# A change to a kernel

A Trainium2 kernel in raw Bass. Each change is traced through the code before it is run; then its result is given, and at the end why.

## The inputs

From the reference program:

~~~python
D_MODEL = 1024
BATCH = 1
SEQ = 256
DEPTH = 2
N_META = 16
LEAD = 128
HG_WIDTH = 512
HG_HEADS = 4
HG_DK = 128
HG_DV = 128
HG_CHUNK = 64
DA_WIDTH = 512
DA_HEADS = 4
DA_DQK = 64
DA_DV = 128
Q_BLOCK = 128
REL_BUCKETS = 32
REL_MAX_DIST = 128
D_FF_DENSE = 2816
N_EXPERTS = 8
TOP_K = 2
D_FF_EXPERT = 3584
MOE_BLOCK = 128
EPS = 1e-6
NEG = -1e30
LB_MAX = 0.999
MIX_WIDTH = HG_WIDTH + DA_WIDTH
W_IN_COLS = 4 * HG_WIDTH + 2 * (DA_HEADS * 2 * DA_DQK) + DA_HEADS * DA_DV
N_DENSE = (DEPTH + 1) // 2
N_MOE = DEPTH // 2
kernel_name = 'hybrid_hgrn2_diffattn_moe'
_drawn_inputs = setup_inputs
def setup_inputs(seed: int = 0) -> dict:
    key = jax.random.key(seed)
    ks = jax.random.split(key, 20)
    f32 = jnp.float32
    nrm = lambda k, shape, scale: jax.random.normal(k, shape, f32) * scale
    gain = lambda k, shape: 1.0 + 0.02 * jax.random.normal(k, shape, f32)
    return {
        'x': nrm(ks[0], (BATCH, SEQ, D_MODEL), 1.0),
        'meta': nrm(ks[1], (N_META, D_MODEL), 1.0),
        'rel_bias': nrm(ks[2], (REL_BUCKETS, DA_HEADS), 0.5),
        'norm_mix': gain(ks[3], (DEPTH, D_MODEL)),
        'w_in': nrm(ks[4], (DEPTH, D_MODEL, W_IN_COLS), D_MODEL ** -0.5),
        'hg_lb_logits': nrm(ks[5], (DEPTH, HG_WIDTH), 0.5),
        'hg_norm_w': gain(ks[6], (DEPTH, HG_DV)),
        'da_lambda': nrm(ks[7], (DEPTH, 4, DA_DQK), 0.1),
        'da_subln_w': gain(ks[8], (DEPTH, DA_DV)),
        'w_out': nrm(ks[9], (DEPTH, MIX_WIDTH, D_MODEL), MIX_WIDTH ** -0.5),
        'norm_ffn': gain(ks[10], (DEPTH, D_MODEL)),
        'dense_w1': nrm(ks[11], (N_DENSE, D_MODEL, D_FF_DENSE), D_MODEL ** -0.5),
        'dense_w3': nrm(ks[12], (N_DENSE, D_MODEL, D_FF_DENSE), D_MODEL ** -0.5),
        'dense_w2': nrm(ks[13], (N_DENSE, D_FF_DENSE, D_MODEL), D_FF_DENSE ** -0.5),
        'moe_router': nrm(ks[14], (N_MOE, D_MODEL, N_EXPERTS), D_MODEL ** -0.5),
        'moe_w1': nrm(ks[15], (N_MOE, N_EXPERTS, D_MODEL, D_FF_EXPERT), D_MODEL ** -0.5),
        'moe_w3': nrm(ks[16], (N_MOE, N_EXPERTS, D_MODEL, D_FF_EXPERT), D_MODEL ** -0.5),
        'moe_w2': nrm(ks[17], (N_MOE, N_EXPERTS, D_FF_EXPERT, D_MODEL), D_FF_EXPERT ** -0.5),
        'final_norm': gain(ks[18], (D_MODEL,)),
    }
def setup_inputs(seed=0):
    import zlib
    import numpy as np
    out = dict(_drawn_inputs(seed))
    spreads = {}
    factors = {'hg_norm_w': 8.956,
     'final_norm': 24.375,
     'da_subln_w': 3.466,
     'hg_lb_logits': 3.027,
     'norm_ffn': 3.079}
    for name, (base, spread) in spreads.items():
        noise = np.random.default_rng([zlib.crc32(name.encode()), seed]).standard_normal(out[name].shape)
        drawn = base * np.exp(spread * noise) if base else spread * noise
        out[name] = jnp.asarray(drawn.astype(out[name].dtype))
    for name, factor in factors.items():
        out[name] = (out[name] * factor).astype(out[name].dtype)
    return out
~~~

## The kernel

This version passes the check below. Parts that the changes do not touch are left out, as marked.

~~~python
from contextlib import ExitStack
import math
import numpy as np
import concourse.bass as bass
from concourse import mybir
P = 128
D = 1024
DC = D // P
META = 16
SEQ = 256
T = META + SEQ
SEG = [(0, META), (META, P), (META + P, P)]
HEADS = 4
HW = 512
# ... lines 15 to 18 left out
FD = 2816
FC = FD // P
FE = 3584
NE = 8
SL = 512
NS = FE // SL
JC = SL // P
RING = 3
SLOT = 4096
HRING = 14
HSLOT = SLOT // 2
UNIT = 1024
NW = 4
AHEAD = NW - 1
OVER = 3
# ... lines 34 to 60 left out
def general_tasks():
    order = [("vec",), ("rel",)] + [("xT", c) for c in range(DC)]
    for l in (0, 1):
        order.append(("ssq", 2 * l))
        order += [("proj", l, s, j) for s in ORDER1 for j in range(JC)]
        order += [("vt", l, "dv", g) for g in range(3)]
        order += [("proj", l, s, j) for s in ORDER2 for j in range(JC)]
# ... lines 68 to 72 left out
        if l == 0:
            order += [("wo", d) for d in range(DC)]
            order.append(("ssq", 1))
            for i in range(0, FC, JC):
                order += [(k, f) for k in ("g", "u") for f in range(i, min(i + JC, FC))]
# ... lines 78 to 85 left out
def prefix_slots():
    slots = []
    for l in (0, 1):
        slots += [("w_in", (l, s)) for s in ORDER1 + ORDER2]
        slots += [("w_out", (l, half)) for half in (0, 1)]
        if l == 0:
            slots += [(w, i) for i in range(-(-FC // JC)) for w in ("w1", "w3")]
            slots += [("w2", (half, i)) for half in (0, 1) for i in range(3)]
# ... lines 94 to 96 left out
def prefix_units():
# ... lines 98 to 102 left out
    for l in (0, 1):
        for s in ORDER1 + ORDER2:
            units += [(SLOT_OF[("w_in", (l, s))], "cols", j, HW, ("proj", l, s, j)) for j in range(JC)]
        if l == 0:
            units += [(SLOT_OF[("w_out", (0, d // 4))], "cols", d % 4, HW, ("wo", d)) for d in range(DC)]
            for i in range(0, FC, JC):
                n = min(JC, FC - i)
                for k, w in (("g", "w1"), ("u", "w3")):
                    units += [(SLOT_OF[(w, i // JC)], "cols", j, n * P, (k, i + j)) for j in range(n)]
            for half in (0, 1):
                for u in range(FC // 2):
                    units.append((SLOT_OF[("w2", (half, u // 4))], "rows", u % 4, HW,
                                  count() if u < FC // 2 - 1 else ("down", half)))
# ... lines 116 to 121 left out
UNITS, UNITS_COUNTED = prefix_units()
UNIT_OF = {u[4]: n for n, u in enumerate(UNITS)}
LAST_UNIT = {u[0]: n for n, u in enumerate(UNITS)}
def expert_slots():
    order = [("w1", 0), ("w3", 0)]
    for s in range(1, NS):
        order += [("w1", s), ("w3", s), ("w2", s - 1)]
    return order + [("w2", NS - 1)]
EXPERT = expert_slots()
EXPERT_AT = {key: n for n, key in enumerate(EXPERT)}
# ... lines 132 to 137 stand in the diff
def build(nc, A, out):
    with ExitStack() as ctx:
        def sb(name, shape, dt=F32):
            return ctx.enter_context(nc.sbuf_tensor(name, shape, dt))
        def sem(name):
            return ctx.enter_context(nc.semaphore(name))
# ... lines 144 to 163 left out
        W_TILES = HRING // 2 * HSLOT
        W_SPLIT = HRING * HSLOT
        W_HT = W_SPLIT + 2 * NW * UNIT
# ... lines 167 to 169 left out
        W_END = W_BIAS + HEADS * T
        ring = at("ring", 0, [P, HRING * HSLOT])
        tiles = at("tiles", W_TILES, [P, 12 * HEADS * T])
        WH = at("w_hi", W_SPLIT, [P, NW, UNIT], F32R)
        WL = at("w_lo", W_SPLIT + NW * UNIT, [P, NW, UNIT], F32R)
# ... lines 175 to 193 left out
        het_hi = at("expert_hT_hi", W_END + 2 * SL, [P, 2, SL], F32R)
        het_lo = at("expert_hT_lo", W_END + 4 * SL, [P, 2, SL], F32R)
        tabs = at("expert_tables", W_END + 6 * SL, [P, 8 * P + DC * NE])
        scratch = nc.dram_tensor("bias_rows", [HEADS, P, RELW], F32, kind="Internal")
# ... lines 198 to 201 left out
        DQ, DK, DV, HV = heads(0), heads(1), heads(2), heads(3)
        EF, SG, Q, G, K, LF, B, ODA = (heads(i) for i in range(4, 12))
# ... lines 204 to 231 left out
        HTOK, UTOK, UTR, NFW, FNW, YS, JUNK, OUTT = h_tok, u_tok, u_tokT, norm_w, norm_w, y_sb, junk, u_tok
        PH, PG, PT = (tabs[:, 2 * i * P:2 * (i + 1) * P].rearrange("p (t s) -> p t s", t=2) for i in range(3))
        IOTA = tabs[:, 6 * P:7 * P]
        UPPER = tabs[:, 7 * P:8 * P]
        ROUT = tabs[:, 8 * P:8 * P + DC * NE].rearrange("p (c e) -> p c e", c=DC)
# ... lines 237 to 255 left out
        TMPG = cols(208, 8)
        banks = [ctx.enter_context(nc.psum_tensor(f"bank{i}", [P, 512], F32)) for i in range(8)]
        g_full = [sem(f"general_full{i}") for i in range(NGB)]
        g_drained = [sem(f"general_drained{i}") for i in range(NGB)]
        def gbank(task):
            return banks[TURN[task] % NGB]
        def full(eng, task):
            i = TURN[task]
            eng.wait_ge(g_full[i % NGB], i // NGB + 1)
        def drained(eng, task):
            i = TURN[task]
            eng.wait_ge(g_drained[i % NGB], i // NGB + 1)
# ... lines 268 to 270 left out
        half_full = [sem(f"half_slot_full{i}") for i in range(HRING)]
        hi_ready = sem("weights_hi_ready")
        lo_ready = sem("weights_lo_ready")
        unit_done = sem("unit_done")
# ... lines 275 to 283 left out
        def half_slot(g):
            return ring[:, (g % HRING) * HSLOT:(g % HRING + 1) * HSLOT]
        def unit_used(eng, n):
            end = UNITS[n][4]
            if end[0] == "count":
                eng.wait_ge(unit_done, end[1])
            elif end[0] == "down":
                eng.wait_ge(down_full, 4 * end[1] + 4)
            else:
                full(eng, end)
        def unit_source(n):
            slot_n, kind, i, width, _ = UNITS[n]
            if kind == "cols":
# ... lines 297 to 299 left out
        def split(buffer, n, chunks):
            return buffer[:, n % NW, :].rearrange("p (c n) -> p c n", c=chunks)
        def expert_unit_used(eng, n, m):
            kind, s = EXPERT[m // 4]
            if m % 4 < 3:
                eng.wait_ge(unit_done, UNITS_COUNTED + n * COUNTED + 3 * (m // 4) + m % 4 + 1)
            elif kind == "w1":
                eng.wait_ge(G_full[s % 2], n * G_USES[s % 2] + s // 2 + 2)
# ... lines 308 to 314 stand in the diff
            src, chunks = unit_source(n)
            act.wait_ge(slot_full[UNITS[n][0] % RING], 16 * (UNITS[n][0] // RING + 1))
            if n >= NW:
                unit_used(act, n - NW)
            act.copy(split(WH, n, chunks), src).then_inc(hi_ready, 1)
        def split_lo(dve, n):
            if n >= len(UNITS):
                return
            src, chunks = unit_source(n)
            dve.wait_ge(hi_ready, n + 1)
            dve.tensor_tensor(split(WL, n, chunks), src, split(WH, n, chunks).bitcast(F32),
                              ALU.subtract).then_inc(lo_ready, 1)
# ... lines 327 to 382 left out
        U_full = [sem(f"up_full{i}") for i in (0, 1)]
        scatter_added = [sem(f"scatter_added{i}") for i in (0, 1)]
        col_ready = sem("routing_column_ready")
        het_hi_ready = sem("expert_hT_hi_ready")
        he_ready = sem("expert_h_ready")
# ... lines 388 to 394 stand in the diff
        mix_float = sem("mix_float_ready")
        out_ready = sem("out_ready")
        out_written = sem("out_written")
        dve_step = sem("dve_step")
        act_step = sem("act_step")
        pool_step = sem("pool_step")
        def chain(eng, signal):
            count = [0]
            def link(ins):
                count[0] += 1
                ins.then_inc(signal, 1)
                eng.wait_ge(signal, count[0])
# ... lines 407 to 421 left out
        def _(sp):
            sp.dma_start(XTOK, A["x"][0].rearrange("(t p) d -> p t d", p=P)).then_inc(x_in, 16)
            sp.dma_start(MTOK, A["meta"]).then_inc(x_in, 16)
            for n, (kind, i) in enumerate(PREFIX):
                if n >= RING:
                    sp.wait_ge(lo_ready, LAST_UNIT[n - RING] + 1)
                if kind == "w_in":
                    c0 = PROJ[i[1]] * HW
                    src = w_in[i[0]][:, :, c0:c0 + HW]
                elif kind == "w_out":
                    src = w_out[i[0]][:, :, i[1] * HW:(i[1] + 1) * HW]
                elif kind == "w2":
                    src = d2[:, 8 * i[1]:min(8 * i[1] + 8, FC), i[0] * HW:(i[0] + 1) * HW]
                else:
                    src = (d1 if kind == "w1" else d3)[:, :, i * SL:min((i + 1) * SL, FD)]
                dst = slot(n)[:, 0:src.shape[1] * src.shape[2]].rearrange("p (c n) -> p c n", c=src.shape[1])
                sp.dma_start(dst, src).then_inc(slot_full[n % RING], 16)
            def half_load(m, expert):
                kind, s = EXPERT[m // 2]
                if kind == "w2":
                    c = s * JC + (m % 2) * 2
                    sp.dma_start(half_slot(m).rearrange("p (c n) -> p c n", c=2),
                                 e2[expert, :, c:c + 2, :]).then_inc(half_full[m % HRING], 16)
                else:
                    c = (m % 2) * 4
# ... lines 447 to 456 stand in the diff
                elif m == HRING // 2:
                    sp.wait_ge(mix_ready, 16)
# ... lines 459 to 472 stand in the diff
        @block.tensor
        def _(pe):
            def bank_free(task):
                i = TURN[task]
                if i >= NGB:
# ... lines 478 to 502 left out
            def split_products(out, w_first, pairs, start, stop):
                for k, (wh, wl, xh, xl) in enumerate(pairs):
                    for p, (w, x) in enumerate(((wh, xh), (wh, xl), (wl, xh))):
                        i = pe.matmul(out, *((w, x) if w_first else (x, w)), start=start and k == 0 and p == 0,
                                      stop=stop and k == len(pairs) - 1 and p == 2)
                return i
            def product(task):
                n = UNIT_OF[task]
                wh, wl = split(WH, n, DC), split(WL, n, DC)
                bank_free(task)
                pe.wait_ge(lo_ready, n + 1)
                fin(split_products(gbank(task)[:, 0:T], True,
                                   [(wh[:, c, :], wl[:, c, :], XH[:, c, :], XL[:, c, :]) for c in range(DC)],
# ... lines 516 to 518 left out
            def to_tokens(l, name, src, k):
                for g, (t0, tn) in enumerate(SEG):
                    task = ("vt", l, name, g)
                    bank_free(task)
                    for h in range(HEADS):
                        i = pe.transpose(gbank(task)[0:tn, h * P:(h + 1) * P], src[:, h, t0:t0 + tn], ident[:, :])
# ... lines 525 to 528 left out
            for l in (0, 1):
                sum_squares(2 * l)
                pe.wait_ge(u_ready, DC * (2 * l + 1))
                for s in ORDER1:
                    for j in range(JC):
                        project(l, s, j)
                drained(pe, ("proj", l, "dv", JC - 1))
# ... lines 536 to 582 left out
                drained(pe, ("proj", l, "hv", JC - 1))
# ... lines 584 to 638 left out
                for n, c in enumerate((4, 5, 6, 7, 0, 1, 2, 3)):
                    task = ("ms", l, c)
                    pe.wait_ge(mix_sq, 2 * l + (1 if c >= 4 else 2))
                    src = LF if c >= 4 else DQ
# ... lines 643 to 647 left out
                if l == 0:
# ... lines 649 to 658 left out
                    for half in (0, 1):
                        for u in range(FC // 2):
                            n = UNIT_OF[("down", 1)] - (2 - half) * (FC // 2) + 1 + u
                            wh, wl = split(WH, n, 2), split(WL, n, 2)
                            pe.wait_ge(lo_ready, n + 1)
# ... lines 664 to 672 left out
                            if u < FC // 2 - 1:
                                i.then_inc(unit_done, 1)
# ... lines 675 to 684 left out
            for half in (0, 1):
                for t in (0, 1):
                    bank_free(("wo1", half, t))
                for u in range(DC // 2):
                    n = UNIT_OF[("wo1", 1, 1)] - (2 - half) * (DC // 2) + 1 + u
                    wh, wl = split(WH, n, 2), split(WL, n, 2)
                    pe.wait_ge(lo_ready, n + 1)
                    last = u == DC // 2 - 1
                    for t in (0, 1):
                        task = ("wo1", half, t)
                        r = slice(META + t * P, META + (t + 1) * P)
                        i = split_products(gbank(task)[:, :], False,
                                           [(wh[:, k, :], wl[:, k, :], XH[:, 2 * u + k, r], XL[:, 2 * u + k, r])
# ... lines 698 to 700 left out
                    if not last:
                        i.then_inc(unit_done, 1)
# ... lines 703 to 712 left out
            for t in (0, 1):
# ... lines 714 to 717 left out
                for c in range(DC):
                    i = pe.matmul(gbank(task)[:, 0:NE], UTR[:, c, t * P:(t + 1) * P], ROUT[:, c, :],
# ... lines 720 to 724 left out
            fin(pe.matmul(gbank(task)[:, 0:NE], UPPER, MASK[:, 0, :], start=True, stop=True), task)
            for task, first in ((("rank", 1), UPPER), (("cnt",), ones[:, :])):
                bank_free(task)
                pe.matmul(gbank(task)[:, 0:NE], ones[:, :], MASK[:, 0, :], start=True, stop=False)
                fin(pe.matmul(gbank(task)[:, 0:NE], first, MASK[:, 1, :], start=False, stop=True), task)
# ... lines 730 to 732 left out
            def gather(n, wait_banks):
                pe.wait_ge(p_ready, n + 1)
                for b in (0, 1):
                    if wait_banks:
                        pe.wait_ge(G_free[b], n * G_USES[b])
                    for c in range(4):
                        o = banks[b][:, c * P:(c + 1) * P]
# ... lines 740 to 743 left out
            def expert_block(n):
                def unit_in(key, u):
                    m = 4 * EXPERT_AT[key] + u
                    pe.wait_ge(lo_ready, len(UNITS) + n * BLOCK_UNITS + m + 1)
                    return (split(b, len(UNITS) + m, 1 if key[0] == "w2" else 2) for b in (WH, WL))
                def up(kind, s):
                    b = s % 2
                    bank0, fulls = (0, G_full) if kind == "w1" else (2, U_full)
                    if kind == "w1":
                        pe.wait_ge(G_free[b], n * G_USES[b] + s // 2 + 1)
                    elif s >= 2:
                        pe.wait_ge(he_ready, n * NS + s - 1)
                    else:
                        pe.wait_ge(scatter_added[b], 2 * n + 1)
                    for u in range(4):
                        wh, wl = unit_in((kind, s), u)
                        i = split_products(banks[bank0 + b][:, :], False,
                                           [(wh[:, k, :], wl[:, k, :], xg_hi[:, 2 * u + k, :], xg_lo[:, 2 * u + k, :])
                                            for k in (0, 1)], u == 0, u == 3)
                        i.then_inc(unit_done if u < 3 else fulls[b], 1)
                def turn_h(s):
                    pe.wait_ge(he_ready, n * NS + s + 1)
                    if s > 0:
                        pe.wait_ge(heT_ready, n * NS + s)
# ... lines 768 to 784 stand in the diff
                    if s == 0:
                        pe.wait_ge(pg_ready, n + 1)
                        for t in (0, 1):
                            i = pe.transpose(banks[7][:, t * P:(t + 1) * P], PG[:, t, :], ident[:, :])
                        i.then_inc(pT_full, 1)
                    else:
                        turn_h(s - 1)
# ... lines 792 to 808 stand in the diff
            pe.wait_ge(regs_ready, 1)
            over = pe.value_load(regs[0:1, 0:1], min_val=0, max_val=OVER)
            for j in range(OVER):
                with pe.If(over > j):
                    expert_block(NE + j)
# ... lines 814 to 819 stand in the diff
            act.dma_start(VEC[40:42, :], A["hg_norm_w"]).then_inc(vec_in, 16)
            act.dma_start(VEC[42:44, :], A["da_subln_w"]).then_inc(vec_in, 16)
            act.dma_start(REL[0:32, :], A["rel_bias"]).then_inc(vec_in, 16)
            act.dma_start(ONEHOT, A["buckets"]).then_inc(vec_in, 16)
            act.dma_start(ident[:, :], A["ident"]).then_inc(consts_in, 16)
            act.dma_start(MASKF, A["masks"]).then_inc(consts_in, 16)
            act.dma_start(LAMIN, A["da_lambda"].rearrange("l a d -> (l a d)").partition_broadcast(P)).then_inc(lam_in, 16)
            full(act, ("rel",))
            drain(act.copy(RELROW, gbank(("rel",))[0:HEADS, 0:RELW]), ("rel",))
# ... lines 829 to 851 left out
            def halves(k):
                for c in range(DC):
                    act.wait_ge(uf_ready, DC * k + c + 1)
                    act.copy(XH[:, c, :], UF[:, c, :]).then_inc(xh_ready, 1)
            def copy_proj(l, s, dst):
                for j in range(JC):
                    task = ("proj", l, s, j)
                    split_hi(act, UNIT_OF[task] + AHEAD)
                    full(act, task)
                    drain(act.copy(dst[:, j, :], gbank(task)[:, 0:T]), task)
            def copy_vt(l, name, k):
                for g, (t0, tn) in enumerate(SEG):
                    task = ("vt", l, name, g)
                    full(act, task)
                    drain(act.copy(vtok[0:tn, k, g, :], gbank(task)[0:tn, :]), task)
            units0 = 0
            av0 = 0
            for n in range(AHEAD):
                split_hi(act, n)
            for l in (0, 1):
# ... lines 872 to 913 left out
                for i in range(16):
# ... lines 915 to 918 left out
                    if s != "hf":
                        task = ("proj", l, s, j)
                        full(act, task)
                        drain(act.copy(dsts[s][:, j, :], gbank(task)[:, 0:T]), task)
# ... lines 923 to 926 left out
                    if i == 5:
                        drained(act, ("proj", l, "hf", JC - 1))
# ... lines 929 to 946 left out
                for g in (0, 1):
# ... lines 948 to 950 left out
                    drain(act.copy(KTOK[0:tn, g, :], gbank(task)[0:tn, :]), task)
# ... lines 952 to 958 left out
                for g in segs_out(l):
# ... lines 960 to 962 left out
                    drain(act.copy(OHG[:, :, t0:t0 + tn],
# ... lines 964 to 980 left out
                for h in (4, 5, 6, 7, 0, 1, 2, 3):
                    act.wait_ge(mix_float, 8 * l + (h + 4) % 8 + 1)
                    act.copy(XH[:, h, o0:T], (ODA if h >= 4 else OHG)[:, h % 4, o0:T]).then_inc(mh_ready, 1)
                if l == 0:
                    for c in range(DC):
                        split_hi(act, UNIT_OF[("wo", c)] + AHEAD)
# ... lines 987 to 990 left out
                    def act_high(f):
                        drained(act, ("u", f))
                        act.copy(act_hi[:, f, :], ACTF[:, f % 2, :]).then_inc(ah_ready, 1)
                    for i in range(0, FC, JC):
                        n = min(JC, FC - i)
                        for f in range(i, i + n):
                            split_hi(act, UNIT_OF[("g", f)] + AHEAD)
                            task = ("g", f)
                            full(act, task)
                            drain(act.activation(SGF[:, f % JC, :], gbank(task)[:, 0:T], ACT.Silu), task)
# ... lines 1001 to 1006 stand in the diff
                        act.wait_ge(down_drained, c + 1)
                        act.activation(SQ[:, c, :], hT[:, c, :], ACT.Square).then_inc(sq_ready, 1)
            act.wait_ge(mix_ready, 16)
            for t in (0, 1):
                for g in (0, 1):
                    task = ("hTt", t, g)
                    full(act, task)
                    drain(act.copy(HTOK[:, t, g * 512:(g + 1) * 512], gbank(task)[:, :]), task)
            for u in range(DC):
                split_hi(act, UNIT_OF[("wo1", 1, 1)] - DC + 1 + u + AHEAD)
# ... lines 1017 to 1023 left out
            for t in (0, 1):
                for g in (0, 1):
                    task = ("rT", t, g)
                    full(act, task)
                    drain(act.copy(UTR[:, 4 * g:4 * g + 4, t * P:(t + 1) * P],
                                   gbank(task)[:, :].rearrange("p (c t) -> p c t", c=4)), task)
            act.wait_ge(top_ready, 2)
            act.activation(GATE2[:, :, 1], GATE2[:, :, 1], ACT.Exp).then_inc(gate_exp, 1)
            def gather_high(b, n):
                act.wait_ge(G_full[b], n)
                act.copy(xg_hi[:, 4 * b:4 * b + 4, :], banks[b][:, :].rearrange("p (c s) -> p c s", c=4)
# ... lines 1035 to 1065 stand in the diff
                        act.wait_ge(G_full[b], n * G_USES[b] + s // 2 + 2)
                        if s >= 2:
                            act.wait_ge(he_ready, n * NS + s - 1)
                        act.activation(SGE[:, b, :], banks[b][:, :], ACT.Silu).then_inc(G_free[b], 1)
                        if s == 0:
# ... lines 1071 to 1081 stand in the diff
            over = act.value_load(regs[0:1, 0:1], min_val=0, max_val=OVER)
# ... lines 1083 to 1088 stand in the diff
            link(act.activation(RSUM[:, 2:4], RSUM[:, 2:4], ACT.Ln, scale=1.0 / D, bias=eps_t[:, 0:1]))
            act.activation(RSUM[:, 2:4], RSUM[:, 2:4], ACT.Exp, scale=-0.5).then_inc(tok_rstd, 1)
        @block.vector
        def _(dve):
            link = chain(dve, dve_step)
            dve.memset(ones[:, :], 1.0)
# ... lines 1095 to 1104 left out
            dve.tensor_reduce(lamt[:, 0:4], LAMP.rearrange("p (k d) -> p k d", d=64), AX.X, ALU.add).then_inc(lam_ready, 1)
# ... lines 1106 to 1109 left out
            link(dve.tensor_tensor(lbt[:, 1, :], vecT[:, 32:36], vecT[:, 36:40], ALU.subtract))
            dve.tensor_scalar(lbt[:, 1, :], lbt[:, 1, :], -FLOOR, None, ALU.min).then_inc(lam_ready, 1)
            for l in (0, 1):
                e = lamt[:, 4 + 2 * l:6 + 2 * l]
                link(dve.tensor_tensor(lamt[:, 8 + l:9 + l], e[:, 1:2], e[:, 0:1], ALU.subtract))
                link(dve.tensor_scalar(lamt[:, 8 + l:9 + l], lamt[:, 8 + l:9 + l], -lam_init(l), None, ALU.add))
                link(dve.tensor_scalar(subw[:, l:l + 1], vecT[:, 42 + l:43 + l], 1.0 - lam_init(l), None, ALU.mult))
            dve.wait_ge(lam_ready, 4)
            link(dve.tensor_scalar(lbt[:, 1, :], lbt[:, 1, :], 1.0, None, ALU.add))
            link(dve.reciprocal(lbt[:, 1, :], lbt[:, 1, :]))
            link(dve.tensor_scalar(lbt[:, 1, :], lbt[:, 1, :], 0.0, LB_MAX, ALU.max, ALU.min))
            dve.tensor_scalar(omlb[:, 1, :], lbt[:, 1, :], -1.0, 1.0, ALU.mult, ALU.add).then_inc(init_done, 1)
# ... lines 1122 to 1125 left out
            def normed(k, col):
# ... lines 1127 to 1130 left out
                for c in range(DC):
                    dve.wait_ge(xh_ready, DC * k + c + 1)
                    dve.tensor_tensor(XL[:, c, :], UF[:, c, :], XH[:, c, :].bitcast(F32),
                                      ALU.subtract).then_inc(u_ready, 1)
            def softmax_in(l, i):
# ... lines 1136 to 1146 left out
                for c in (0, 1):
                    ins = dve.scalar_tensor_tensor(S2[b][0:qn, c, 0:kn], banks[3 + c][0:qn, 0:kn], 0.125,
                                                   bias[0:qn, h, b0:b0 + kn], ALU.mult, ALU.add)
# ... lines 1150 to 1153 left out
            def softmax_out(l, i):
# ... lines 1155 to 1166 left out
                dve.scalar_tensor_tensor(AA[b][0:qn, 0:kn], S2[b][0:qn, 0, 0:kn], r[:, 0:1], AA[b][0:qn, 0:kn],
                                         ALU.mult, ALU.add).then_inc(a_ready, 1)
            units0 = 0
            lv0 = 0
            for l in (0, 1):
# ... lines 1172 to 1251 left out
                for h in (4, 5, 6, 7, 0, 1, 2, 3):
                    dve.wait_ge(mh_ready, 8 * l + (h + 4) % 8 + 1)
                    dve.tensor_tensor(XL[:, h, o0:T], (ODA if h >= 4 else OHG)[:, h % 4, o0:T],
                                      XH[:, h, o0:T].bitcast(F32), ALU.subtract).then_inc(mix_ready, 1)
                units0 += len(units)
                lv0 += len(levels)
                if l == 0:
                    for d in range(DC):
# ... lines 1260 to 1262 left out
                        drain(dve.tensor_tensor(hT[:, d, :], hT[:, d, :], gbank(task)[:, 0:T], ALU.add), task)
                    drained(dve, ("wo", DC - 1))
                    normed(1, 16)
                    def act_low(f):
                        dve.wait_ge(ah_ready, f + 1)
                        dve.tensor_tensor(act_lo[:, f, :], ACTF[:, f % 2, :], act_hi[:, f, :].bitcast(F32),
                                          ALU.subtract).then_inc(al_ready, 1)
                    for i in range(0, FC, JC):
# ... lines 1271 to 1273 left out
                        for f in range(i, i + n):
# ... lines 1275 to 1280 left out
                            drain(dve.tensor_tensor(ACTF[:, f % 2, :], SGF[:, f % JC, :], gbank(task)[:, 0:T],
                                                    ALU.mult), task)
                            act_low(f)
                    for half in (0, 1):
                        for u in range(FC // 2):
                            split_lo(dve, UNIT_OF[("u", FC - 1)] + 1 + half * (FC // 2) + u + AHEAD)
                        for d in range(4):
                            dve.wait_ge(down_full, 4 * half + d + 1)
                            h = hT[:, 4 * half + d, :]
                            dve.tensor_tensor(h, h, banks[(3 + 4 * half + d) % 8][:, 0:T], ALU.add
                                              ).then_inc(down_drained, 1)
                    dve.wait_ge(down_drained, 8)
            for half in (0, 1):
                for u in range(DC // 2):
                    split_lo(dve, UNIT_OF[("wo1", 1, 1)] - (2 - half) * (DC // 2) + 1 + u + AHEAD)
                for t in (0, 1):
# ... lines 1297 to 1300 left out
                    drain(dve.tensor_tensor(h, h, gbank(task)[:, :], ALU.add), task)
# ... lines 1302 to 1307 left out
            for t in (0, 1):
                task = ("logit", t)
                full(dve, task)
                drain(dve.tensor_copy(LG[:, t, :], gbank(task)[:, 0:NE]), task)
# ... lines 1312 to 1315 left out
                for k in (0, 1):
                    link(dve.tensor_scalar(OH[:, t, k, :], IOTA[:, 0:NE], IDXF[:, t, k:k + 1], None, ALU.is_equal))
                dve.tensor_tensor(MASK[:, t, :], OH[:, t, 0, :], OH[:, t, 1, :], ALU.add).then_inc(mask_ready, 1)
                dve.tensor_tensor(GATE2[:, t, 1:2], MX[:, t, 1:2], MX[:, t, 0:1], ALU.subtract).then_inc(top_ready, 1)
            dve.wait_ge(mask_ready, 2)
            dve.wait_ge(gate_exp, 1)
            link(dve.tensor_scalar(GATE2[:, :, 0], GATE2[:, :, 1], 1.0, None, ALU.add))
# ... lines 1323 to 1325 left out
            for t in (0, 1):
                link(dve.tensor_scalar(TMP8[:, t, :], OH[:, t, 0, :], GATE2[:, t, 0:1], None, ALU.mult))
                link(dve.scalar_tensor_tensor(GX[:, t, 0:NE], OH[:, t, 1, :], GATE2[:, t, 1:2], TMP8[:, t, :],
                                              ALU.mult, ALU.add))
                task = ("rank", t)
                full(dve, task)
                link(dve.tensor_scalar(TMP8[:, t, :], gbank(task)[:, 0:NE], 1.0, None, ALU.add))
                drain(dve.tensor_tensor(TMP8[:, t, :], TMP8[:, t, :], MASK[:, t, :], ALU.mult), task)
                drained(dve, task)
                link(dve.tensor_scalar(RM[:, t, 0:NE], TMP8[:, t, :], -1.0, None, ALU.add))
            full(dve, ("cnt",))
            drain(dve.tensor_scalar(OV, gbank(("cnt",))[:, 0:NE], float(P), None, ALU.is_gt), ("cnt",))
            drained(dve, ("cnt",))
            link(dve.tensor_tensor_scan(CUM, ONE8, OV, 0.0, ALU.mult, ALU.add))
            link(dve.tensor_copy(EID[:, 0:1], CUM[:, 7:8]))
            for j in range(OVER):
                link(dve.tensor_scalar(SEL, CUM, float(j + 1), None, ALU.is_equal))
                link(dve.tensor_tensor(SEL, SEL, OV, ALU.mult))
                link(dve.tensor_tensor(TMPG, SEL, IOTA[:, 0:NE], ALU.mult))
                link(dve.tensor_reduce(EID[:, 1 + j:2 + j], TMPG, AX.X, ALU.add))
                for t in (0, 1):
                    link(dve.tensor_scalar(TMP8[:, t, :], RM[:, t, 0:NE], -float(P), None, ALU.add))
                    link(dve.tensor_tensor(TMP8[:, t, :], TMP8[:, t, :], SEL, ALU.mult))
                    link(dve.tensor_reduce(RM[:, t, NE + j:NE + j + 1], TMP8[:, t, :], AX.X, ALU.add))
# ... lines 1350 to 1355 stand in the diff
                                  xg_hi[:, 4 * b:4 * b + 4, :].bitcast(F32), ALU.subtract).then_inc(G_free[b], 1)
            def onehot(n, step):
                dve.tensor_copy(TMPG[:, 0:2], RM[:, :, n]).then_inc(col_ready, 1)
                dve.wait_ge(col_ready, step)
                for t in (0, 1):
# ... lines 1361 to 1371 stand in the diff
                dve.wait_ge(col_ready, 2 * n + 2)
                for t in (0, 1):
                    ins = dve.tensor_scalar(PG[:, t, :], PH[:, t, :], TMPG[:, 4 + t:5 + t], None, ALU.mult)
                ins.then_inc(pg_ready, 1)
                dve.wait_ge(pg_ready, n + 1)
# ... lines 1377 to 1388 stand in the diff
                                      ALU.subtract).then_inc(heT_ready, 1)
                def product(s):
                    b = s % 2
                    dve.wait_ge(U_full[b], n * U_USES[b] + s // 2 + 1)
                    dve.wait_ge(G_free[b], n * G_USES[b] + s // 2 + 2)
# ... lines 1394 to 1401 stand in the diff
                        low(m + AHEAD)
                        if kind == "w3" and u == 0 and s > 0:
                            turn(s - 1)
                        m += 1
# ... lines 1406 to 1422 stand in the diff
            for j in range(OVER):
                with dve.If(over > j):
                    expert_block(NE + j)
            dve.wait_ge(fnw_in, 16)
            dve.memset(stat[:, 0:1], 0.0).then_inc(tok_sum, 1)
# ... lines 1428 to 1432 left out
        def _(pool):
            link = chain(pool, pool_step)
            pool.wait_ge(init_done, 2)
            for l in (0, 1):
                pool.wait_ge(f_sig, l + 1)
                for h in range(HEADS):
                    ins = pool.tensor_scalar(LF[:, h, :], SG[:, h, :], omlb[:, l, h:h + 1], lbt[:, l, h:h + 1],
                                             ALU.mult, ALU.add)
                ins.then_inc(f_gate, 1)
                full(pool, ("vt", l, "dv", 2))
                drained(pool, ("proj", l, "hq", JC - 1))
# ... lines 1444 to 1448 left out
                for t0, tn in SEG[0:2]:
                    end = B[:, :, t0 + tn - 1:t0 + tn].to_broadcast([P, HEADS, tn])
                    ins = pool.tensor_tensor(KEND[:, :, t0:t0 + tn], end, B[:, :, t0:t0 + tn], ALU.subtract)
                ins.then_inc(kdiff, 1)
                drained(pool, ("proj", l, "hg", JC - 1))
# ... lines 1454 to 1462 left out
                full(pool, ("proj", l, "hv", JC - 1))
# ... lines 1464 to 1466 left out
                def difference(v):
# ... lines 1468 to 1470 left out
                    for half in (0, 1):
                        src = level_part(B, m, half)
                        ref = level_part(B, m, 0)
                        ref = ref[:, :, m - 1:m] if m <= 8 else ref[:, :, :, m - 1:m]
                        ins = pool.tensor_tensor(level_part(DD[v % 2], m, half), src,
                                                 ref.to_broadcast(list(src.shape)), ALU.subtract)
# ... lines 1477 to 1545 left out
~~~

## The check

Each version is built for the chip and then run in the instruction-level simulator with its race detector on. The run must end, and the outputs must be finite and agree with the reference within bounds. A version can fail by a data race, a semaphore race, a deadlock, NaN or inf, wrong values, a read of memory that it has not written, or a refusal by the build. The simulator fills memory that was never written with NaN and refuses most reads of bytes that still belong to an earlier tile.

## Change 1, to the kernel above

~~~diff
--- before.py
+++ after.py
@@ -132,6 +132,7 @@
 BLOCK_HALVES = 2 * len(EXPERT)
 BLOCK_UNITS = 4 * len(EXPERT)
 assert BLOCK_HALVES % HRING == 0 and BLOCK_UNITS % NW == 0
+EARLY = AHEAD // 2 + 1
 COUNTED = 3 * len(EXPERT)
 G_USES = [5, 4]
 U_USES = [6, 5]
@@ -308,7 +309,7 @@
             elif kind == "w3":
                 eng.wait_ge(U_full[s % 2], n * U_USES[s % 2] + s // 2 + 1)
             else:
-                eng.wait_ge(down_done, n * NS + s + 1)
+                eng.wait_ge(down_done, n * NS + s + 2)
         def split_hi(act, n):
             if n >= len(UNITS):
                 return
@@ -388,7 +389,8 @@
         heT_full = sem("expert_hT_full")
         heT_ready = sem("expert_hT_ready")
         down_done = sem("expert_down_done")
-        y_ready = sem("expert_y_ready")
+        y_half_full = sem("expert_y_half_full")
+        y_ready = [sem(f"expert_y_ready{i}") for i in (0, 1)]
         pT_full = sem("scatter_onehot_full")
         pT_ready = sem("scatter_onehot_ready")
         xg_hi_ready = sem("gathered_hi_ready")
@@ -447,10 +449,14 @@
                     sp.dma_start(half_slot(m).rearrange("p (c n) -> p c n", c=4),
                                  (e1 if kind == "w1" else e3)[expert, :, c:c + 4, s * SL:(s + 1) * SL]
                                  ).then_inc(half_full[m % HRING], 16)
-            def block_load(expert, blk):
-                for m in range(BLOCK_HALVES):
-                    sp.wait_ge(lo_ready, len(UNITS) + blk * BLOCK_UNITS + 2 * (m - HRING) + 2)
-                    half_load(m, expert)
+            def load_when_split(m, expert, blk):
+                sp.wait_ge(lo_ready, len(UNITS) + blk * BLOCK_UNITS + 2 * (m - HRING) + 2)
+                half_load(m, expert)
+            def block_load(expert, blk, after):
+                for m in range(EARLY, BLOCK_HALVES):
+                    load_when_split(m, expert, blk)
+                for m in range(EARLY):
+                    load_when_split(m, after, blk + 1)
             for m in range(BLOCK_HALVES):
                 if m < 2 * RING:
                     sp.wait_ge(lo_ready, LAST_UNIT[len(PREFIX) - RING + m // 2] + 1)
@@ -459,14 +465,17 @@
                 elif m >= HRING:
                     sp.wait_ge(lo_ready, len(UNITS) + 2 * (m - HRING) + 2)
                 half_load(m, 0)
-            with sp.Fori(1, NE) as e:
-                block_load(e, e)
+            for m in range(EARLY):
+                load_when_split(m, 1, 1)
+            with sp.Fori(1, NE - 1) as e:
+                block_load(e, e, e + 1)
             sp.wait_ge(regs_ready, 1)
             over = sp.value_load(regs[0:1, 0:1], min_val=0, max_val=OVER)
             eids = [sp.value_load(regs[0:1, 1 + j:2 + j], min_val=0, max_val=NE - 1) for j in range(OVER)]
+            block_load(NE - 1, NE - 1, eids[0])
             for j in range(OVER):
                 with sp.If(over > j):
-                    block_load(eids[j], NE + j)
+                    block_load(eids[j], NE + j, eids[min(j + 1, OVER - 1)])
             sp.wait_ge(out_ready, 1)
             sp.dma_start(out[0].rearrange("(t p) d -> p t d", p=P), OUTT[:, :, :]).then_inc(out_written, 16)
             sp.wait_ge(out_written, 16)
@@ -768,17 +777,26 @@
                     for j in range(JC):
                         i = pe.transpose(banks[4][:, j * P:(j + 1) * P], HE[:, s % 2, j * P:(j + 1) * P], ident[:, :])
                     i.then_inc(heT_full, 1)
+                def down_part(s, j, half):
+                    wh, wl = unit_in(("w2", s), j)
+                    c = slice(j * P, (j + 1) * P)
+                    d = slice(half * 512, (half + 1) * 512)
+                    return split_products(banks[5 + half][:, :], False,
+                                          [(wh[:, 0, d], wl[:, 0, d], het_hi[:, s % 2, c], het_lo[:, s % 2, c])],
+                                          s == 0 and j == 0, s == NS - 1 and j == JC - 1)
                 def down(s):
                     pe.wait_ge(heT_ready, n * NS + s + 1)
                     for j in range(JC):
-                        wh, wl = unit_in(("w2", s), j)
-                        c = slice(j * P, (j + 1) * P)
-                        for half in (0, 1):
-                            d = slice(half * 512, (half + 1) * 512)
-                            i = split_products(banks[5 + half][:, :], False,
-                                               [(wh[:, 0, d], wl[:, 0, d], het_hi[:, s % 2, c], het_lo[:, s % 2, c])],
-                                               s == 0 and j == 0, s == NS - 1 and j == JC - 1)
-                        i.then_inc(unit_done if j < JC - 1 else down_done, 1)
+                        down_part(s, j, 0)
+                        down_part(s, j, 1).then_inc(unit_done if j < JC - 1 else down_done, 1)
+                def down_last():
+                    s = NS - 1
+                    pe.wait_ge(heT_ready, n * NS + s + 1)
+                    for j in range(JC):
+                        i = down_part(s, j, 0)
+                    i.then_inc(y_half_full, 1)
+                    for j in range(JC):
+                        down_part(s, j, 1).then_inc(unit_done if j < JC - 1 else down_done, 1)
                 pe.wait_ge(G_free[1], n * G_USES[1] + 1)
                 for s in range(NS):
                     up("w1", s)
@@ -792,17 +810,17 @@
                     up("w3", s)
                     if s > 0:
                         down(s - 1)
+                turn_h(NS - 1)
                 gather(n + 1, True)
-                turn_h(NS - 1)
-                down(NS - 1)
+                down_last()
                 pe.wait_ge(pT_ready, n + 1)
-                pe.wait_ge(y_ready, 2 * n + 2)
-                for t in (0, 1):
-                    for half in (0, 1):
-                        if t == 1:
-                            pe.wait_ge(scatter_added[half], 2 * n + 2)
-                        pe.matmul(banks[2 + half][:, :], PT[:, t, :], YS[:, half * 512:(half + 1) * 512],
-                                  start=True, stop=True).then_inc(U_full[half], 1)
+                for half in (0, 1):
+                    pe.wait_ge(y_ready[half], n + 1)
+                    for t in (0, 1):
+                        if half == 1:
+                            pe.wait_ge(scatter_added[t], 2 * n + 2)
+                        pe.matmul(banks[2 + t][:, :], PT[:, t, :], YS[:, half * 512:(half + 1) * 512],
+                                  start=True, stop=True).then_inc(U_full[t], 1)
             gather(0, False)
             with pe.Fori(0, NE) as e:
                 expert_block(e)
@@ -814,6 +832,7 @@
         @block.scalar
         def _(act):
             link = chain(act, act_step)
+            act.preload_act_table_set("natural_log_exp_and_others")
             act.dma_start(VEC[0:16, :], A["norm_mix"].rearrange("l (c p) -> (l c) p", p=P)).then_inc(vec_in, 16)
             act.dma_start(VEC[16:32, :], A["norm_ffn"].rearrange("l (c p) -> (l c) p", p=P)).then_inc(vec_in, 16)
             act.dma_start(VEC[32:40, :], A["hg_lb_logits"].rearrange("l (c p) -> (l c) p", p=P)).then_inc(vec_in, 16)
@@ -1001,6 +1020,7 @@
                         for f in range(i, i + n):
                             split_hi(act, UNIT_OF[("u", f)] + AHEAD)
                             act_high(f)
+                    act.preload_act_table_set("natural_log_exp_and_others")
                     for u in range(FC):
                         split_hi(act, UNIT_OF[("u", FC - 1)] + 1 + u + AHEAD)
                     for c in range(DC):
@@ -1035,31 +1055,39 @@
                          ).then_inc(xg_hi_ready, 1)
             for b in (0, 1):
                 gather_high(b, 1)
+            def high_unit(n, m):
+                half = m // 2
+                if m % 2 == 0:
+                    act.wait_ge(half_full[half % HRING],
+                                n * (16 * BLOCK_HALVES // HRING) + 16 * (half // HRING + 1))
+                if m >= NW:
+                    expert_unit_used(act, n, m - NW)
+                elif type(n) is not int or n > 0:
+                    expert_unit_used(act, n - 1, BLOCK_UNITS + m - NW)
+                else:
+                    unit_used(act, len(UNITS) + m - NW)
+                src = half_slot(half)[:, (m % 2) * UNIT:(m % 2 + 1) * UNIT]
+                act.copy(WH[:, (len(UNITS) + m) % NW, :], src).then_inc(hi_ready, 1)
             def expert_block(n):
                 def high(m):
-                    if m >= BLOCK_UNITS:
-                        return
-                    half = m // 2
-                    if m % 2 == 0:
-                        act.wait_ge(half_full[half % HRING],
-                                    n * (16 * BLOCK_HALVES // HRING) + 16 * (half // HRING + 1))
-                    if m >= NW:
-                        expert_unit_used(act, n, m - NW)
-                    src = half_slot(half)[:, (m % 2) * UNIT:(m % 2 + 1) * UNIT]
-                    act.copy(WH[:, (len(UNITS) + m) % NW, :], src).then_inc(hi_ready, 1)
+                    if m < BLOCK_UNITS:
+                        high_unit(n, m)
+                    else:
+                        high_unit(n + 1, m - BLOCK_UNITS)
                 def turn(s):
                     act.wait_ge(heT_full, n * NS + s + 1)
                     if s >= 2:
-                        act.wait_ge(down_done, n * NS + s - 1)
+                        act.wait_ge(down_done, n * NS + s)
                     act.copy(het_hi[:, s % 2, :], banks[4][:, :]).then_inc(het_hi_ready, 1)
-                for m in range(AHEAD):
-                    high(m)
                 m = 0
                 for kind, s in EXPERT:
                     for u in range(4):
                         high(m + AHEAD)
                         if kind == "w3" and u == 0 and s > 0:
                             turn(s - 1)
+                        if (kind, s) == ("w2", NS - 1) and u == 0:
+                            act.wait_ge(y_half_full, n + 1)
+                            act.copy(YS[:, 0:512], banks[5][:, :]).then_inc(y_ready[0], 1)
                         m += 1
                     if kind == "w1":
                         b = s % 2
@@ -1071,11 +1099,12 @@
                             act.wait_ge(pT_full, n + 1)
                             act.copy(PT, banks[7][:, 0:2 * P].rearrange("p (t s) -> p t s", t=2)).then_inc(pT_ready, 1)
                     if (kind, s) == ("w2", NS - 2):
+                        turn(NS - 1)
                         for b in (0, 1):
                             gather_high(b, n * G_USES[b] + G_USES[b] + 1)
-                        turn(NS - 1)
-                act.wait_ge(down_done, n * NS + NS)
-                act.copy(YS[:, 0:512], banks[5][:, :]).then_inc(y_ready, 1)
+            for m in range(AHEAD):
+                high_unit(0, m)
+            act.preload_act_table(ACT.Silu)
             with act.Fori(0, NE) as e:
                 expert_block(e)
             act.wait_ge(regs_ready, 1)
@@ -1083,6 +1112,7 @@
             for j in range(OVER):
                 with act.If(over > j):
                     expert_block(NE + j)
+            act.preload_act_table_set("natural_log_exp_and_others")
             act.wait_ge(tok_sum, 3)
             for t in (0, 1):
                 link(act.activation(JUNK[:, :], HTOK[:, t, :], ACT.Square, accum_out=RSUM[:, 2 + t:3 + t]))
@@ -1350,6 +1380,11 @@
                     link(dve.tensor_tensor(TMP8[:, t, :], GX[:, t, 0:NE], SEL, ALU.mult))
                     link(dve.tensor_reduce(GX[:, t, NE + j:NE + j + 1], TMP8[:, t, :], AX.X, ALU.add))
             dve.tensor_copy(regs[:, 0:4], EID).then_inc(regs_ready, 1)
+            def low_unit(n, m):
+                dve.wait_ge(hi_ready, len(UNITS) + n * BLOCK_UNITS + m + 1)
+                i = (len(UNITS) + m) % NW
+                src = half_slot(m // 2)[:, (m % 2) * UNIT:(m % 2 + 1) * UNIT]
+                dve.tensor_tensor(WL[:, i, :], src, WH[:, i, :].bitcast(F32), ALU.subtract).then_inc(lo_ready, 1)
             def gather_low(b, n):
                 dve.wait_ge(xg_hi_ready, 2 * n + b + 1)
                 dve.tensor_tensor(xg_lo[:, 4 * b:4 * b + 4, :], banks[b][:, :].rearrange("p (c s) -> p c s", c=4),
@@ -1361,11 +1396,12 @@
                     ins = dve.tensor_scalar(PH[:, t, :], IOTA, TMPG[:, t:t + 1], None, ALU.is_equal)
                 ins.then_inc(p_ready, 1)
             dve.wait_ge(regs_ready, 1)
+            for b in (0, 1):
+                dve.memset(TMPG[:, 6 + b:7 + b], 0.0).then_inc(scatter_added[b], 1)
+            dve.memset(TMPG[:, 3:4], 0.0).then_inc(down_done, 1)
             onehot(0, 1)
             for b in (0, 1):
                 gather_low(b, 0)
-            for b in (0, 1):
-                dve.memset(TMPG[:, 6 + b:7 + b], 0.0).then_inc(scatter_added[b], 1)
             def expert_block(n):
                 dve.wait_ge(p_ready, n + 1)
                 dve.tensor_copy(TMPG[:, 4:6], GX[:, :, n]).then_inc(col_ready, 1)
@@ -1377,12 +1413,7 @@
                 dve.wait_ge(G_full[1], n * G_USES[1] + 1)
                 onehot(n + 1, 2 * n + 3)
                 def low(m):
-                    if m >= BLOCK_UNITS:
-                        return
-                    dve.wait_ge(hi_ready, len(UNITS) + n * BLOCK_UNITS + m + 1)
-                    i = (len(UNITS) + m) % NW
-                    src = half_slot(m // 2)[:, (m % 2) * UNIT:(m % 2 + 1) * UNIT]
-                    dve.tensor_tensor(WL[:, i, :], src, WH[:, i, :].bitcast(F32), ALU.subtract).then_inc(lo_ready, 1)
+                    low_unit(n, m)
                 def turn(s):
                     dve.wait_ge(het_hi_ready, n * NS + s + 1)
                     dve.tensor_tensor(het_lo[:, s % 2, :], banks[4][:, :], het_hi[:, s % 2, :].bitcast(F32),
@@ -1394,8 +1425,6 @@
                     if s >= 2:
                         dve.wait_ge(heT_full, n * NS + s - 1)
                     dve.tensor_tensor(HE[:, b, :], SGE[:, b, :], banks[2 + b][:, :], ALU.mult).then_inc(he_ready, 1)
-                for m in range(AHEAD):
-                    low(m)
                 m = 0
                 for kind, s in EXPERT:
                     for u in range(4):
@@ -1406,17 +1435,19 @@
                     if kind == "w3":
                         product(s)
                     if (kind, s) == ("w2", NS - 2):
+                        turn(NS - 1)
                         for b in (0, 1):
                             gather_low(b, n + 1)
-                        turn(NS - 1)
-                dve.wait_ge(down_done, n * NS + NS)
-                dve.tensor_copy(YS[:, 512:1024], banks[6][:, :]).then_inc(y_ready, 1)
-                for t in (0, 1):
-                    for half in (0, 1):
-                        dve.wait_ge(U_full[half], n * U_USES[half] + (5 if half == 0 else 4) + t)
+                dve.wait_ge(down_done, n * NS + NS + 1)
+                dve.tensor_copy(YS[:, 512:1024], banks[6][:, :]).then_inc(y_ready[1], 1)
+                for half in (0, 1):
+                    for t in (0, 1):
+                        dve.wait_ge(U_full[t], n * U_USES[t] + (5 if t == 0 else 4) + half)
                         h = HTOK[:, t, half * 512:(half + 1) * 512]
-                        dve.tensor_tensor(h, h, banks[2 + half][:, :], ALU.add
-                                          ).then_inc(scatter_added[half], 1)
+                        dve.tensor_tensor(h, h, banks[2 + t][:, :], ALU.add
+                                          ).then_inc(scatter_added[t], 1)
+            for m in range(AHEAD):
+                low_unit(0, m)
             with dve.Fori(0, NE) as e:
                 expert_block(e)
             over = dve.value_load(regs[0:1, 0:1], min_val=0, max_val=OVER)
~~~

### Trace

1. Hunks in order.
 - `EARLY = AHEAD // 2 + 1` = 2.
 - `expert_unit_used`: the w2 case waits `down_done` one higher.
 - Semaphores: `y_half_full` is new and `y_ready` becomes two.
 - SP: each block loads halves 2..41 and then halves 0,1 of the next; the loop ends at NE-1, and block 7 follows the `eids` loads.
 - PE: `down` is cut into `down_part`; `down_last` does bank 5 for all j, then bank 6. `turn_h(NS - 1)` moves ahead of `gather`. The scatter runs half outer, t inner, into banks 2+t.
 - ACT: `high_unit` runs over block ends, three units are split before the loop, the YS copy moves, three set preloads and one Silu preload are added.
 - DVE: `low_unit`, a memset of TMPG column 3 that increments `down_done`, memsets moved before `onehot(0, 1)`, `turn(NS-1)` before `gather_low`, scatter loop order.

2. Constants. NS = 7, `EXPERT` has 21 entries, so there are 42 halves and 84 units per block and COUNTED = 63. w1 of s is entry 3s-1, w3 is 3s, w2 of s-1 is 3s+1 (s >= 1). Entry 19 is w2 5 (units 76..79) and entry 20 is w2 6 (units 80..83).

3. Loads. Does an early load overwrite a live ring half? For m=0, blk n+1, the wait is len + (n+1)*84 - 26 = len + n*84 + 58. That means halves 0..28 of block n are split. Half 28 is the previous owner of ring slot 0 (28 % 14 = 0). For m=1 the value is 60, matching half 29. Half 41 waits 56, which is lower, so SP meets them in ascending order. `half_full` rises by 48 per slot per block, and `high_unit(n + 1, 0)` waits (n+1)*48 + 16, the fourth load of slot 0 counted from half 0 of block n. These agree.

4. Which experts? After block 0, halves 0,1 come from expert 1. `Fori(1, NE - 1)` runs e = 1..6 and prefetches 2..7. Then `block_load(NE - 1, NE - 1, eids[0])` completes expert 7 and prefetches for block 8. If `over` is 0, `eids[0]` is a sum over a zero `SEL`, so it is 0, in range. ACT always splits three units of the next block: unit 0 waits half 0 and unit 2 waits half 1. Both stray DMAs are therefore awaited. With over = 3, the last `after` is eids[2], harmless filler for block 11.

5. `down_done` gets increments from two engines. Can a wait be met by the wrong one? The DVE memset comes before `onehot(0, 1)`, whose `p_ready` increment `gather(0, False)` awaits on PE. Every PE increment follows that, so value 1 is the memset alone and down(s) of block n makes n*7 + s + 2. `expert_unit_used` waits s+2, ACT `turn(s)` waits n*7 + s, which is down(s-2), and DVE waits n*7 + 8, which is down(6). All match.

6. First trip of the loop: `high(3)` with register n = 0 calls `expert_unit_used(n - 1, 83)`, giving -7 + 6 + 2 = 1. That waits only for the memset. Is the last prefix unit's WH buffer free by then? DVE reaches the memset after `regs_ready`, behind reads of `logit` banks. Those matmuls follow the wo1 matmuls on PE, and the Trainium skill's tensor page states that matmuls start and complete in program order. The wait thus orders it. Units 0..2 call `unit_used(len - 4 + m)` explicitly.

7. Middle trip, block end. ACT at m=80 does high(83), which waits unit 79, i.e. `down_done` n*7 + 7 from down(5). DVE low(83) follows. PE `down_last` first half needs lo of 80..83 in four buffers (NW = 4), all resident, then `y_half_full` is n+1. ACT copies bank 5 while PE writes bank 6, a different bank. Then high(84) waits unit_done ... + 60 + 1, from `down_part(6, 0, 1)`. PE is already running that without waiting on ACT, so no cycle. High(85) and (86) follow units 81 and 82. In the next trip high(3) waits n*7 + 8 for unit 83. In total unit_done still gains 63.

8. DVE for units 84..86: `half_slot(42)` and `half_slot(43)` wrap to slots 0 and 1, and index (len+m) % 4 agrees with ACT since 84 % 4 = 0. WL reuse is covered through `hi_ready`, which ACT raises only after the PE use.

9. Turn and gather order. PE does turn_h(6), gather(n+1), down_last. ACT does turn(6), gather_high; DVE does turn(6), gather_low. Same order on all three. PE turn_h(6) waits he_ready 7, from product(6), which DVE issues at entry 18, before. ACT turn(6) waits `down_done` n*7 + 6 = down(4), the earlier reader of het buffer 0. In the next block turn(0) reuses buffer 0 after down(6); ACT's high(3) has waited it. Turn(1) reuses buffer 1 after down(5), covered too. Bank 4 for the next turn_h(0) is free since `down_last` waited heT_ready n*7 + 7.

10. YS and banks 5, 6. PE reads YS half 0 after `y_ready[0]` n+1 and half 1 after `y_ready[1]` n+1. Next block's down(0) overwrites banks 5 and 6 after both waits on the PE queue. YS rewrite in block n+1 follows `y_half_full` n+2 or `down_done`, both later on PE than the scatter of n.

11. Scatter. Bank 2 gets 4 ups then two scatters (U_USES 6), bank 3 three ups and two (5). DVE waits 5 + half for t = 0 and 4 + half for t = 1. PE's half 1 waits `scatter_added[t]` 2n+2, i.e. memset plus 2n plus the half 0 add. Next block's up w3 for s<2 waits 2(n+1)+1 = 2n+3, after both adds. First scatter writes: bank 2 was last read by product(6), behind he_ready 7; bank 3 by product(5). Row block t and column `half` pair correctly with `HTOK[:, t, half*512...]`. DVE copies YS half 1 before its adds and PE issues half 0 without it, so neither waits in a ring.

12. PT is rewritten by ACT after `pT_full` n+2, later on PE than scatter n. SGE for s = 0 of the next block: ACT passed heT_full of s = 6, which is behind product(6). `TMPG[:, 3:4]` is within the 8 columns; onehot uses 0:2, gates 4:6, memsets 6:8. The earlier TMPG uses are linked.

13. Overflow: n = 8 is a Python int, so high(3) calls expert_unit_used(7, 83). If the branch is skipped, units 0..2 of block 8 are split and never multiplied; `hi_ready` and `lo_ready` have no later exact count to upset. The early loads touch slots 0 and 1 only, below W_TILES (slot 7). The final phase's addresses are in left-out lines, but JUNK and OUTT already coexisted with loads into those slots during the router phase.

14. Preloads: `preload_act_table_set` and `preload_act_table` change only which set is active. The Trainium skill says a load is normally put before every activation that needs one. How the builder accepts these calls is not visible; nothing shown contradicts it.

15. Forecast: no fault found. The riskiest new access is the first-trip split of unit 3, whose own wait is met by the `down_done` memset after `regs_ready`: the line `dve.memset(TMPG[:, 3:4], 0.0).then_inc(down_done, 1)` before `onehot(0, 1)`. A pass is expected, with small doubt over the preload calls and the negative register term.

Verdict before the run: it passes the check (chance of passing: 84 in 100).

### Result

The version passed the check.

## Why change 1 passed

A near version deadlocked:

~~~text
DeadlockException: Deadlock detected!
simulate(): machine quiescent with 38 timeline(s) still parked — deadlock:
  core 0 I-10266: parked on SemWait { wait: SyncWait { sync_type: semaphore, id: 201, ant_name: Some("expert_y_half_full"), wait_mode: sem_ge_reg, wait_value: None, wait_reg: Some("Activation_tmp_9867") }, receive_overhead_ns: 8 }
  core 0 I-12937: parked on SemWait { wait: SyncWait { sync_type: semaphore, id: 123, ant_name: Some("weights_hi_ready"), wait_mode: sem_ge_reg, wait_value: None, wait_reg: Some("DVE_tmp_12934") }, receive_overhead_ns: 7 }
[cut]
~~~

From that version to this one (the hunks that bear on the fault; 4 others are left out):

~~~diff
--- before.py
+++ after.py
@@ -1086,4 +1086,7 @@
                         if kind == "w3" and u == 0 and s > 0:
                             turn(s - 1)
+                        if (kind, s) == ("w2", NS - 1) and u == 0:
+                            act.wait_ge(y_half_full, n + 1)
+                            act.copy(YS[:, 0:512], banks[5][:, :]).then_inc(y_ready[0], 1)
                         m += 1
                     if kind == "w1":
@@ -1100,6 +1103,4 @@
                         for b in (0, 1):
                             gather_high(b, n * G_USES[b] + G_USES[b] + 1)
-                        act.wait_ge(y_half_full, n + 1)
-                        act.copy(YS[:, 0:512], banks[5][:, :]).then_inc(y_ready[0], 1)
             for m in range(AHEAD):
                 high_unit(0, m)
~~~

The easiest place to break is the end of an expert block. `down_last` runs all four j for bank 5 before `i.then_inc(y_half_full, 1)`, and each `unit_in` waits `lo_ready`, so that increment needs units 80..83 split. ACT splits `AHEAD` = 3 units ahead. Entry 19 (w2 of `NS - 2`) covers m = 76..79 and therefore splits only 79..82; unit 83 is split by `high(m + AHEAD)` at m = 80, the first trip of entry 20.

The near version put `act.wait_ge(y_half_full, n + 1)` at the end of entry 19, before that split. ACT then waits for PE, PE likely for `lo_ready` of unit 83, and DVE for `hi_ready` of unit 83. The message prints two parties: ACT on `expert_y_half_full` (I-10266) and DVE on `weights_hi_ready` (I-12937). PE's wait falls in the cut part.

The passing version waits under `if (kind, s) == ("w2", NS - 1) and u == 0:`, after `high(83)`. That split waits only for unit 79, which ends in `down(5)`, before `down_last` on PE, so no cycle forms. The rule comes from the code: ACT must issue every split that PE needs before the increment ACT waits for.

The trace in hindsight. The forecast was right. Step 7 decided it: it places high(83) at m=80 ahead of the bank 5 copy, notes that the first half of `down_last` needs lo of 80..83, and shows that high(83) waits only for unit 79. Step 13 on JUNK and OUTT rested on left-out lines, and step 14 left open whether the builder accepts the preload calls. The pass settles both doubts for this build and the simulator's run, and the negative register term of step 15 as well; a run on a chip is not run.

To carry over. When a consumer's loop is reordered so that one signal comes only after several buffered units, count which units the splitting engine has issued at the point where it waits for that signal; all units the signal needs must be among them.
